# A change to a kernel

A Trainium2 kernel in Tile. Each change is traced through the code before it is run; then its result is given, and at the end why.

## The inputs

From the reference program:

~~~python
D_MODEL = 2048
BATCH = 1
SEQ = 256
DEPTH = 2
GRID_W = 64
EPS = 1e-6
ROPE_THETA = 10000.0
MIX_HALF = D_MODEL // 2
GLA_DV = 128
GLA_DK = GLA_DV // 2
GLA_HEADS = MIX_HALF // GLA_DV
GLA_LOWRANK = 16
GLA_TAU = 16.0
GLA_CHUNK = 64
NA_DH = 128
NA_HEADS = MIX_HALF // NA_DH
NA_KH = 8
NA_KW = 16
SSD_INNER = MIX_HALF
SSD_HEADDIM = 64
SSD_HEADS = SSD_INNER // SSD_HEADDIM
SSD_GROUPS = 2
SSD_STATE = 128
SSD_CONV = 5
SSD_CHUNK = 128
SSD_CONV_DIM = SSD_INNER + 2 * SSD_GROUPS * SSD_STATE
SWA_DH = 128
SWA_HEADS = MIX_HALF // SWA_DH
SWA_KV_HEADS = SWA_HEADS // 4
SWA_WINDOW = 128
SWA_BLOCK = 128
FFN_HIDDEN = -(-8 * D_MODEL // (3 * 256)) * 256
N_EVEN = (DEPTH + 1) // 2
N_ODD = DEPTH // 2
EVEN_SPLITS = (GLA_HEADS * GLA_DK, GLA_HEADS * GLA_DK, GLA_HEADS * GLA_DV, GLA_HEADS * GLA_DV,
               2 * GLA_LOWRANK, NA_HEADS * NA_DH, NA_HEADS * NA_DH, NA_HEADS * NA_DH)
EVEN_IN = sum(EVEN_SPLITS)
EVEN_MIX = GLA_HEADS * GLA_DV + NA_HEADS * NA_DH
def setup_inputs(seed: int = 0) -> dict:
    key = jax.random.key(seed)
    ks = jax.random.split(key, 24)
    f32 = jnp.float32
    def nrm(k, shape, scale):
        return jax.random.normal(k, shape, f32) * scale
    ne, no = N_EVEN, N_ODD
    dt0 = jnp.exp(jax.random.uniform(ks[17], (no, 2, SSD_HEADS), f32,
                                     minval=math.log(1e-3), maxval=math.log(1e-1)))
    return {
        'x': nrm(ks[0], (BATCH, SEQ, D_MODEL), 1.0),
        'norm_gains': 1.0 + nrm(ks[1], (DEPTH, 4, D_MODEL), 0.05),
        'ffn_w_gate': nrm(ks[2], (DEPTH, D_MODEL, FFN_HIDDEN), D_MODEL ** -0.5),
        'ffn_w_up': nrm(ks[3], (DEPTH, D_MODEL, FFN_HIDDEN), D_MODEL ** -0.5),
        'ffn_w_down': nrm(ks[4], (DEPTH, FFN_HIDDEN, D_MODEL), FFN_HIDDEN ** -0.5),
        'even_w_in': nrm(ks[5], (ne, D_MODEL, EVEN_IN), D_MODEL ** -0.5),
        'even_w_out': nrm(ks[6], (ne, EVEN_MIX, D_MODEL), EVEN_MIX ** -0.5),
        'gla_w_decay': nrm(ks[7], (ne, 2, GLA_LOWRANK, GLA_HEADS * GLA_DK), GLA_LOWRANK ** -0.5),
        'gla_b_decay': nrm(ks[8], (ne, 2, GLA_HEADS * GLA_DK), 0.1),
        'gla_norm': 1.0 + nrm(ks[9], (ne, GLA_HEADS * GLA_DV), 0.05),
        'na_rpb': nrm(ks[10], (ne, NA_HEADS, 2 * NA_KH - 1, 2 * NA_KW - 1), 0.1),
        'odd_w_in': nrm(ks[11], (no, D_MODEL, ODD_IN), D_MODEL ** -0.5),
        'odd_w_out': nrm(ks[12], (no, ODD_MIX, D_MODEL), ODD_MIX ** -0.5),
        'ssd_conv_w': nrm(ks[13], (no, SSD_CONV, SSD_CONV_DIM), SSD_CONV ** -0.5),
        'ssd_conv_b': nrm(ks[14], (no, SSD_CONV_DIM), 0.02),
        'ssd_dt_bias': dt0 + jnp.log(-jnp.expm1(-dt0)),
        'ssd_a_log': jnp.log(jax.random.uniform(ks[15], (no, 2, SSD_HEADS), f32, minval=1.0, maxval=16.0)),
        'ssd_d': 1.0 + nrm(ks[16], (no, SSD_HEADS), 0.1),
        'ssd_norm': 1.0 + nrm(ks[18], (no, SSD_INNER), 0.05),
        'swa_sink': nrm(ks[19], (no, SWA_HEADS), 0.5),
    }
def setup_inputs(seed=0):
    import zlib
    import numpy as np
    out = dict(_drawn_inputs(seed))
    spreads = {}
    factors = {'ssd_conv_b': 3.598, 'swa_sink': 29.378}
    for name, (base, spread) in spreads.items():
        noise = np.random.default_rng([zlib.crc32(name.encode()), seed]).standard_normal(out[name].shape)
        drawn = base * np.exp(spread * noise) if base else spread * noise
        out[name] = __import__('jax').numpy.asarray(drawn.astype(out[name].dtype))
    for name, factor in factors.items():
        out[name] = (out[name] * factor).astype(out[name].dtype)
    return out
~~~

## The kernel

This version passes the check below. Parts that the changes do not touch are left out, as marked.

~~~python
from collections import deque
import numpy as np
import concourse.bass as bass
import concourse.tile as tile
from concourse import mybir
F32 = mybir.dt.float32
F32R = mybir.dt.float32r
U8 = mybir.dt.uint8
AF = mybir.ActivationFunctionType
ALU = mybir.AluOpType
AX = mybir.AxisListType
PSUM = bass.MemoryType.PSUM
P = 128
D = 2048
T = 256
# ... lines 16 to 19 left out
CH = 2048
# ... lines 21 to 25 left out
RPW = 64
PREP = 200
TLSIM = True
NORM = 400
RATE0, WIDTH0 = 1.0, 5
RATE1, WIDTH1 = .9, 7
NCHUNK = 306
NQUAD = 72
LHALF = (9, 10, 331, 332)
# ... lines 35 to 46 stand in the diff
    "cc": (("swm", (2, 256)), ("ropet", (2, 2, 128))),
    "cd": (("tri", (2, 128)), ("convw", (12, 5)), ("convb", (12,)), ("dtb", (1,)),
           ("alog", (1,)), ("dskip", (8,)), ("sink", (8,)), ("snT", (8,))),
}
def constants():
    i = np.arange(P)
    lv = np.zeros((P, len(LVLS) + 1, P), np.float32)
    for j, h in enumerate(LVLS):
        blk, half = i // (2 * h), (i // h) % 2
        lv[:, j] = (blk[:, None] == blk[None, :]) & (half[:, None] != half[None, :])
# ... lines 57 to 64 left out
    half = 64
    inv = (np.float32(10000.0) ** (-np.arange(half, dtype=np.float32) / np.float32(half))).astype(np.float32)
# ... lines 67 to 70 left out
    tri = np.zeros((P, 2, P), np.float32)
    tri[:, 0] = 0.25 * (i[None, :] >= i[:, None])
    tri[:, 1] = 0.25 * (i[None, :] <= i[:, None])
    return {"ident": np.eye(P, dtype=np.float32), "lv": lv, "nawin": nawin,
            "swm": swmask, "ropet": rope, "tri": tri}
class Trunk:
    def __init__(self, tc, dr, out, stage=99):
        self.tc, self.nc, self.dr, self.out, self.stage = tc, tc.nc, dr, out, stage
        self.plan = []
# ... lines 80 to 86 stand in the diff
        self.n = 0
        self.pinned = {}
# ... lines 89 to 95 stand in the diff
        return f"{s}_{self.n}"
    def slot(self, shape, dt=F32, nm="s4"):
        return self.s4.tile(shape, dt, tag="s4", name=self.nm(nm))
    def tmp(self, shape, dt=F32, nm="t2"):
        return self.t2.tile(shape, dt, tag="t2", name=self.nm(nm))
    def mtmp(self, shape, dt=F32, nm="t2m"):
        return self.t2m.tile(shape, dt, tag="t2m", name=self.nm(nm))
    def small(self, shape, nm="sm", tag="sm"):
        return self.smp.tile(shape, F32, tag=tag, name=self.nm(nm))
    def mx(self, shape=(P, 512), nm="mx"):
        return self.pmx.tile(list(shape), F32, tag="mx", name=self.nm(nm))
    def spawn(self, gen):
        self.bg.append(gen)
    def step(self):
        for g in self.bg[:self.width]:
            if next(g, self) is self:
                self.bg.remove(g)
    def tick(self, n=1.0):
        self.credit += n * self.rate
        while self.credit >= 1.0:
            self.credit -= 1.0
            self.step()
# ... lines 118 to 136 stand in the diff
            self.prep()
        n = 2 if kind == "A" else 8
        return [tuple(v.rearrange("p (k n) -> p k n", k=n) for v in self.ready.popleft()) for _ in range(2)]
    def prep(self):
        while len(self.early) < 4 and self.nraw < 2 * NCHUNK:
            self.load_half()
        if not self.early:
            return
        self.nready += 1
        f = self.lhalf if self.nready in LHALF else self.halves if self.nready > FINE else self.quarters
        self.ready.append(f(self.early.popleft()))
    def lhalf(self, src):
        nc = self.nc
        with self.tc.high_priority(offset=PREP):
            hi = self.whi.tile([P, 1024], F32R, tag="whi", name=self.nm("whi"))
            self.pin(nc.scalar.copy(hi, src))
# ... lines 153 to 158 stand in the diff
            hi = self.whi.tile([P, 1024], F32R, tag="whi", name=self.nm("whi"))
            lo = self.wlo.tile([P, 1024], F32R, tag="wlo", name=self.nm("wlo"))
# ... lines 161 to 174 stand in the diff
        while len(self.pending) > self.lag:
            self.pending.popleft()()
    def flush(self):
        while self.pending:
            self.pending.popleft()()
    def unit_a(self, chunks, xk, evac, loose=None):
        nc = self.nc
        last = len(chunks) - 1
        ps = {}
        def part(t, ci, w, kt0, half):
            if ci == 0 and half == 0:
                ps[t] = self.pacc.tile([P, 512], F32, tag="acc", name=self.nm("acc"))
            for k in (2 * half, 2 * half + 1):
                wh, wl = w[half]
                xh, xl = xk(kt0 + k, t)
                s, e = ci == 0 and k == 0, ci == last and k == 3
                self.pin(nc.tensor.matmul(ps[t], xh, wh[:, k % 2], start=s, stop=False))
                self.pin(nc.tensor.matmul(ps[t], xh, wl[:, k % 2], start=False, stop=False))
                self.pin(nc.tensor.matmul(ps[t], xl, wh[:, k % 2], start=False, stop=e))
# ... lines 194 to 199 stand in the diff
            w = self.chunk("A", name, idx, k0, n0)
            if self.tight and (loose is None or ci < loose):
                for half in range(2):
                    part(0, ci, w, kt0, half)
                    part(1, ci, w, kt0, half)
# ... lines 205 to 212 stand in the diff
    def unit_b2(self, name, n0, xt):
        nc = self.nc
        self.flush()
        w = self.chunk("B", name, 0, 0, n0)
        ps = self.pacc.tile([P, 2, T], F32, tag="acc", name=self.nm("acc2"))
        for kt in range(16):
            wh, wl = w[kt // 8]
            wide = lambda s, e: nc.tensor.matmul(ps, wh[:, kt % 8], self.joined(kt, xt), start=s, stop=e)
            if kt < 15:
                wide(kt == 0, False)
            nc.tensor.matmul(ps[:, 0], wl[:, kt % 8], xt[0][kt // 4][:, kt % 4, :], start=False, stop=False)
# ... lines 224 to 227 left out
        t = self.tmp([P, T], nm="half")
        nc.scalar.copy(t, ps[:, 1])
        nc.vector.tensor_add(t, ps[:, 0], t)
        return t
    def unit_l(self, name, n0, xt, out, row):
        nc = self.nc
        self.flush()
        w = self.chunk("L", name, 0, 0, n0)
        ps = self.pacc.tile([P, 2, T], F32, tag="acc", name=self.nm("accl"))
# ... lines 237 to 241 left out
        nc.scalar.copy(t[:, 0], ps[0:48, 1])
        nc.scalar.copy(t[:, 1], ps[64:112, 0])
# ... lines 244 to 246 left out
    def unit_b(self, name, idx, n0, xt, kind="B"):
        nc = self.nc
        self.flush()
        w = self.chunk(kind, name, idx, 0, n0)
        ps = self.pacc.tile([P, T], F32, tag="acc", name=self.nm("accb"))
        for kt in range(16):
            wh, wl = w[kt // 8]
            xh, xl = xt[0][kt // 4][:, kt % 4, :], xt[1][kt // 4][:, kt % 4, :]
            nc.tensor.matmul(ps, wh[:, kt % 8], xh, start=kt == 0, stop=False)
            nc.tensor.matmul(ps, wh[:, kt % 8], xl, start=False, stop=False)
            nc.tensor.matmul(ps, wl[:, kt % 8], xh, start=False, stop=kt == 15)
# ... lines 258 to 260 left out
    def new_xt(self, n=4, nm="xt"):
        return ([self.slot([P, 4, T], F32R, nm + "h") for _ in range(n)],
                [self.slot([P, 4, T], F32R, nm + "l") for _ in range(n)])
    @staticmethod
    def xk(xt):
        def f(kt, t):
            sl = slice(t * P, (t + 1) * P)
            return xt[0][kt // 4][:, kt % 4, sl], xt[1][kt // 4][:, kt % 4, sl]
        return f
    def split(self, ps, hi, lo, gcol=None, tmp=None):
        nc = self.nc
        if gcol is not None:
            t = (tmp or self.tmp)([P, 4, P], nm="gx")
            nc.vector.tensor_tensor(out=t, in0=ps, in1=gcol.unsqueeze(2).broadcast_to([P, 4, P]), op=ALU.mult)
            ps = t
        nc.scalar.copy(hi, ps)
        nc.vector.tensor_sub(lo, ps, hi.bitcast(F32))
    def pin(self, ins):
        eng = ins.ins.engine
        if str(eng).split(".")[-1] in self.pinning:
            if eng in self.pinned:
                self.tc.add_manual_dep(ins.ins, self.pinned[eng], mybir.DependencyInfo(
                    mybir.DependencyClass.NoSync, mybir.DependencyReason.DATA), reason="order")
            self.pinned[eng] = ins.ins.name
        return ins
    def transpose4(self, src):
        ps = self.mx([P, 4, P], "tp")
        for j in range(4):
            self.pin(self.nc.tensor.transpose(ps[:, j, :], src[:, j * P:(j + 1) * P], self.ident))
        return ps
    def rstd(self, ssp, n, dim, out, eps=EPS):
        nc = self.nc
        if n > 1:
            s = self.small([P, 1], "ss")
            nc.vector.reduce_sum(out=s, in_=ssp, axis=AX.X)
        else:
            s = ssp
        m = self.small([P, 1], "ms")
        nc.vector.tensor_scalar(out=m, in0=s, scalar1=1.0 / dim, scalar2=eps, op0=ALU.mult, op1=ALU.add)
        nc.gpsimd.tensor_tensor(out=out, in0=m, in1=self.mhalf, op=ALU.pow)
    def sumsq(self, src, acc, scale=1.0):
        j = self.junk.tile([P, 512], mybir.dt.bfloat16, tag="junk", name=self.nm("sq"))
        return self.nc.scalar.activation(j, src, AF.Square, scale=scale, accum_out=acc)
    def begin_norm(self, li, gi):
        nc = self.nc
        xt = ([None] * 4, [None] * 4, [None] * 4)
# ... lines 307 to 312 stand in the diff
                xt[0][j], xt[1][j] = xt[2][j][:, 0], xt[2][j][:, 1]
            if j == 0:
                ssp[t] = self.small([P, 4], "nss", "nss")
                rs[t] = self.keep.tile([P, 1], F32, tag="nrs", bufs=4, name=self.nm("nrs"))
            sl = slice(t * P, (t + 1) * P)
            hi, lo = xt[0][j][:, :, sl], xt[1][j][:, :, sl]
            with self.tc.high_priority(offset=NORM):
# ... lines 320 to 344 stand in the diff
        row = self.keep.tile([P, T], F32, tag="rstdB", bufs=1, name=self.nm("rstdB"))
        ps = self.mx([P, T], "rb")
        for t in range(2):
            dg = self.tmp([P, P], nm="dg")
            nc.vector.tensor_scalar(out=dg, in0=self.ident, scalar1=rs[t], scalar2=None, op0=ALU.mult)
            nc.tensor.matmul(ps[:, t * P:(t + 1) * P], self.ones[:, 0:P], dg, start=True, stop=True)
        nc.vector.tensor_copy(row, ps)
        return row
    def post(self, li, gi, nseg, after, f=None, before=None):
        nc = self.nc
        given = f is not None
        f = f or [[None, None], [None, None]]
        gb = [None] * 4
        ssp = [self.small([P, 4], "pss", "pss") for _ in range(2)]
        rs = [self.small([P, 1], "prs", "prs") for _ in range(2)]
        prod = [[None] * 4, [None] * 4]
        state = {"si": 0}
        def reload():
            self.x = [[None, None], [None, None]]
            for t in range(2):
                for j in range(2):
                    self.load_x(t, j, nc.gpsimd)
        def seg(mk, xk):
            si = state["si"]
            state["si"] += 1
            last = si == nseg - 1
            if last:
                if before is None:
                    reload()
                for n in range(4):
                    gb[n] = self.mtmp([P, 512], nm="gb")
                    self.tc.keep_in_program_order(nc.gpsimd.dma_start(
                        out=gb[n], in_=self.dr["norm_gains"][li, gi, n * 512:(n + 1) * 512].partition_broadcast(P)))
            def add(t, ps, n, pin=False):
                if f[t][n // 2] is None:
                    f[t][n // 2] = self.slot([P, 1024], nm="f")
                d = f[t][n // 2][:, (n % 2) * 512:(n % 2) * 512 + 512]
                if si == 0 and not given:
                    nc.scalar.copy(d, ps)
                else:
                    i = nc.vector.tensor_add(d, d, ps)
                    if pin:
                        self.pin(i)
                return d
            live = {}
            def run(prog):
                for c in prog.split():
                    if c == "p":
                        self.prep()
                        continue
                    if c == "q":
                        self.pending.popleft()()
                        continue
                    t, j = int(c[0].islower()), int(c[1])
                    if c[0] not in "Xx":
                        if live[t, j] is not None:
                            next(live[t, j], None)
                        continue
                    s2 = slice((j % 2) * 512, (j % 2) * 512 + 512)
                    xs, d = self.x[t][j // 2][:, s2], prod[t][j]
                    with self.tc.high_priority(offset=NORM):
                        self.pin(nc.vector.scalar_tensor_tensor(out=xs, in0=d, scalar=rs[t], in1=xs,
                                                                op0=ALU.mult, op1=ALU.add))
                        live[t, j] = after(t, j, xs)
            for n in range(4):
                def evac(t, ps, n=n):
                    if not last:
                        return add(t, ps, n)
                    if n == 3 and t == 0:
                        self.prep()
                        self.pinning = ("PE", "DVE")
                    with self.tc.high_priority(offset=NORM):
                        d = add(t, ps, n, n == 3)
                        self.sumsq(d, ssp[t][:, n:n + 1], D ** -0.5)
                        if n == 2:
                            nc.vector.reduce_sum(out=rs[t], in_=ssp[t][:, 0:3], axis=AX.X)
                            nc.vector.tensor_scalar_add(rs[t], rs[t], EPS)
                        if n == 3:
                            nc.scalar.activation(ssp[t][:, 3:4], ssp[t][:, 3:4], AF.Identity, bias=rs[t])
                            nc.gpsimd.tensor_tensor(out=rs[t], in0=ssp[t][:, 3:4], in1=self.mhalf, op=ALU.pow)
                        p = prod[t][n] = d if n < 3 else self.tmp([P, 512], nm="pg")
                        i = (nc.gpsimd if n < 2 - t else nc.vector).tensor_mul(out=p, in0=d, in1=gb[n])
                        if n == 3:
                            self.pin(i)
                    if n == 3 and t == 0:
                        self.pinning = ("PE",)
                        self.pending.popleft()()
                        self.pending.popleft()()
                        self.pinning = ("PE", "DVE")
                if before is not None:
# ... lines 435 to 437 left out
                if last and n == 2:
                    self.pinned = {}
                    self.pinning = ("PE",)
                self.unit_a(mk(n), xk, evac, len(mk(n)) - 1 if n == 1 else None)
            if last:
                run(PROG[0])
                assert not self.pending
                def end():
                    run(PROG[2])
                    self.pinning = ()
                self.pending.extend((lambda: run(PROG[1]), lambda: None, end, lambda: None))
        return seg
    def ffn(self, li, norm, after):
        nc = self.nc
        xt, rs, _ = norm
        xk = self.xk(xt)
        def gate_up(b, take):
# ... lines 455 to 458 left out
            def ev_up(t, ps):
                h = self.tmp([P, 512], nm="h")
                nc.vector.scalar_tensor_tensor(out=h, in0=ps, scalar=rs[t], in1=sg[t], op0=ALU.mult, op1=ALU.mult)
                take(t, self.transpose4(h))
            self.unit_a([("ffn_w_gate", li, 512 * c, 512 * b, 4 * c) for c in range(4)], xk, ev_gate)
            self.unit_a([("ffn_w_up", li, 512 * c, 512 * b, 4 * c) for c in range(4)], xk, ev_up)
        f = [[self.slot([P, 1024], nm="f") for _ in range(2)] for _ in range(2)] + [self.slot([P, 1024], nm="fu")]
        self.rate, self.width = 1.0, 1
        for pi, pair in enumerate(PAIRS):
            self.squeue.extend((li, b, n) for p in COLS[pi] for b, n in (
# ... lines 469 to 522 left out
    def combos(self, h, whole):
# ... lines 524 to 529 left out
        def part(key, src):
            hi, lo = out[key]
# ... lines 532 to 538 left out
        put("t1", d)
        e = self.tmp([P, 4, P], nm="sd")
        nc.vector.tensor_sub(e, d, h[0, 0])
        put("t2", e)
# ... lines 543 to 547 left out
        put("t3", k)
# ... lines 549 to 552 left out
    def quads(self, li, pair, cols, ops, f, first):
        nc = self.nc
        for _ in range(SETTLE):
            yield
        for p in cols:
            n0, n1 = 2 * p, 2 * p + 1
            raw = {}
            def add(dst, src):
                with self.tc.high_priority(offset=PREP):
                    for a, b in zip(dst, src):
# ... lines 563 to 565 left out
            def form(key):
                if key == "t1":
                    add(r(0, n0), r(0, n1))
                if key == "t2":
                    add(r(0, n0), r(1, n1))
                    add(r(0, n1), r(1, n1))
                if key == "t4":
                    add(r(0, n0), r(1, n0))
                return {"b11": r(0, n0), "t1": r(0, n0), "t2": r(0, n0), "b22": r(1, n1) if key == "b22" else None,
                        "t3": r(0, n1), "b21": r(1, n0) if key == "b21" else None, "t4": r(0, n0)}[key]
            order = ("b11", "t1", "t2", "b22", "t3", "b21", "t4")
            ready = deque()
            def prep():
                for key in order:
                    w = form(key)
                    for i in range(2):
                        ready.append(self.halves(w[i]))
                        if i == 1 and key in ("b22", "t3", "t4"):
                            self.sload()
                        if key == "t4" and i == 0:
                            self.sload()
                        yield
            ahead = prep()
# ... lines 589 to 591 left out
            into = {"b11": ((c(0, n0), 1, True), (u, 1, True)), "t1": ((c(0, n1), 1, True), (c(1, n1), 1, True)),
                    "t2": ((u, 1, False),), "b22": ((c(0, n1), 1, False),),
                    "t3": ((c(1, n0), 1, True), (c(1, n1), -1, False)),
                    "b21": ((c(0, n0), 1, False),), "t4": ((c(1, n0), 1, False),)}
            for _ in range(AHEAD):
                next(ahead, None)
            for key in order:
                ps = self.mx([P, 512], "sq")
                x = ops[key]
                for i in range(2):
                    next(ahead, None)
                    wh, wl = (v.rearrange("p (k n) -> p k n", k=2) for v in ready.popleft())
                    for k in range(2):
                        s, e = i == 0 and k == 0, i == 1 and k == 1
                        xh, xl = x[0][:, 2 * i + k], x[1][:, 2 * i + k]
                        nc.tensor.matmul(ps, xh, wh[:, k], start=s, stop=False)
                        nc.tensor.matmul(ps, xh, wl[:, k], start=False, stop=False)
                        nc.tensor.matmul(ps, xl, wh[:, k], start=False, stop=e)
                    if i == 0:
                        yield
                for d, sign, new in into[key]:
                    if first and new:
                        nc.scalar.copy(d, ps)
# ... lines 615 to 617 left out
    def load_x(self, t, j, eng, half=None):
        if not half:
            self.x[t][j] = self.slot([P, 1024], nm="x")
        a, b = (0, 1024) if half is None else (512 * half, 512 * half + 512)
        with self.tc.high_priority():
            self.tc.keep_in_program_order(eng.dma_start(
                out=self.x[t][j][:, a:b], in_=self.xsrc[t][:, j * 1024 + a:j * 1024 + b]))
    def load_const(self, key, eng):
        parts = CONST_PARTS[key]
        n = sum(int(np.prod(p[1])) for p in parts)
        k = self.const.tile([P, n], F32, name=key) if key == "ca" else self.slot([P, n], nm=key)
        self.tc.keep_in_program_order(eng.dma_start(out=k, in_=self.dr[key]))
        c = 0
        for name, shape in parts:
# ... lines 632 to 636 left out
            elif len(shape) == 3:
                v = v.rearrange("p (a b c) -> p a b c", a=shape[0], b=shape[1])
            setattr(self, name, v)
    def setup(self, ctx):
        nc, tc, dr = self.nc, self.tc, self.dr
# ... lines 642 to 645 left out
        self.raw = pool("raw", 5)
        self.whi = pool("whi", 7)
        self.wlo = pool("wlo", 7)
        self.s4 = pool("s4", 18)
        self.s8 = pool("s8", 4)
        self.t2 = pool("t2", 4)
        self.t2m = pool("t2m", 6)
        self.junk = pool("junk", 1)
        self.pacc = pool("pacc", 4, space=PSUM)
        self.pmx = pool("pmx", 4, space=PSUM)
        self.dram = pool("dram", 1, space=bass.MemoryType.DRAM)
        self.xsrc = [self.dr["x"][t * P:(t + 1) * P] for t in range(2)]
        self.mhalf = self.const.tile([P, 1], F32, name="mhalf")
# ... lines 659 to 675 stand in the diff
        nc = self.nc
        if c is None:
            nc.vector.tensor_mul(out, ps, row)
        else:
            nc.vector.scalar_tensor_tensor(out=out, in0=ps, scalar=c, in1=row, op0=ALU.mult, op1=ALU.mult)
    def nat_unit(self, name, n0, key, silu2=False):
        rs, nc = self.in_rs, self.nc
        dst = []
        def evac(t, ps):
            if t == 0:
                dst.append(self.slot([P, 2, 512], nm=key))
            o = dst[0][:, t]
            nc.scalar.activation(o, ps, AF.Copy, scale=rs[t])
            if silu2:
                th = self.tmp([P, 512], nm="th")
                nc.scalar.activation(th, o, AF.Tanh, scale=0.5)
                nc.vector.scalar_tensor_tensor(out=o, in0=th, scalar=1.0, in1=o, op0=ALU.add, op1=ALU.mult)
            if t == 1:
                self.have[key] = dst[0]
        self.unit_a([(name, 0, 512 * c, n0, 4 * c) for c in range(4)], self.xk(self.in_xt), evac)
    def need(self, *keys):
        while any(k not in self.have for k in keys):
            yield
    def out_seg(self, seg, name, mix, ks, keys):
        self.until(lambda: all(k in self.have for k in keys))
        seg(lambda n: [(name, 0, 512 * q, 512 * n, 4 * q) for q in ks], self.xk(mix))
# ... lines 702 to 704 left out
    def even_mixers(self, norm, after):
        nc = self.nc
        self.have = {}
        self.in_xt, self.in_rs, _ = norm
# ... lines 709 to 718 left out
        nc.gpsimd.dma_start(out=lv, in_=self.dr["lv"])
# ... lines 720 to 724 left out
        for half in range(2):
            self.spawn(self.gla(half, lrT, mix))
        for half in range(2):
            t = self.slot([P, 2, 2, T], nm="gqk")
            for j in range(2):
                c0 = (2 * half + j) * P
                self.mul_row(t[:, 1, j], self.unit_b2(w, 512 + c0, xt), row)
                self.mul_row(t[:, 0, j], self.unit_b2(w, c0, xt), row, 0.125)
            self.have[f"qk{half}"] = t
# ... lines 734 to 753 left out
    def gla(self, half, lrT, mix):
        b = yield from self.gla_decay(half, lrT)
        yield from self.need(f"qk{half}")
        at, cr = yield from self.gla_attn(half, self.have[f"qk{half}"], b)
        yield from self.need(f"gv{half}", f"sg{half}")
        yield from self.gla_out(half, at, cr, self.have[f"gv{half}"], self.have[f"sg{half}"], mix)
        self.have[f"gla{half}"] = True
    def gla_decay(self, half, lrT):
# ... lines 762 to 764 left out
        for d in range(2):
            ps = self.mx([P, 2, T], "gz")
            for j in range(2):
                hp = 2 * half + j
                r = slice(32 * d, 32 * d + 16)
# ... lines 770 to 780 left out
        nc.vector.tensor_tensor_scan(b[:, 0], self.restart, m[:, 0], 0.0, ALU.mult, ALU.add)
        nc.vector.tensor_tensor_scan(b[:, 1][:, ::-1], self.restart, m[:, 1][:, ::-1], 0.0, ALU.mult, ALU.add)
        yield
        return b
    def gla_scores(self, e):
        res = [self.mx([P, 2, 2, P], "gs") for _ in range(2)]
        for tt in range(2):
            for j in range(2):
                c = j * T + tt * P
                for i in range(2):
                    r = slice(64 * i, 64 * i + 64)
# ... lines 792 to 799 left out
    def gla_attn(self, half, qk, b):
        nc = self.nc
        qkf = qk.rearrange("p a j t -> p a (j t)")
        at = self.slot([P, 2, 4, P], nm="gat")
# ... lines 804 to 829 left out
        for i, ps in enumerate(self.gla_scores(e)):
# ... lines 831 to 882 left out
    def na_head(self, u, h, nq, nk, mix):
# ... lines 884 to 886 left out
        src = bass.AP(tensor=rp.tensor, offset=rp.offset + 5 * RPW + 16 + 15 - (P - 1),
                      ap=[[1, P], [RPW, 6], [1, GRID]])
        self.tc.keep_in_program_order(nc.gpsimd.dma_start(out=b, in_=src))
# ... lines 890 to 906 left out
        ps = self.mx([P, 2, T], "as")
        sc = self.mtmp([P, 2, T], nm="sc")
        mxv = self.small([P, 2], "mxv", "mxv")
        nm = self.small([P, 2], "nmx", "mxv")
# ... lines 911 to 930 left out
        for _ in range(AY):
# ... lines 932 to 966 left out
    def odd_mixers(self, norm, after):
        nc = self.nc
        self.have, self.acs = {}, {}
        self.in_xt, self.in_rs, _ = norm
        xt, rs, w = self.in_xt, self.in_rs, "odd_w_in"
        mix = ([None] * 4, [None] * 4)
        xk = self.xk(xt)
# ... lines 974 to 992 left out
        ssp = self.small([P, 2, 2], "yss", "yss")
# ... lines 994 to 1025 left out
        ps = self.unit_b("odd_w_in", 0, 1024 + c * P, xt)
# ... lines 1027 to 1102 left out
    def ac_rows(self, k):
# ... lines 1104 to 1106 left out
        self.tc.keep_in_program_order(self.nc.gpsimd.dma_start(
            out=self.acs[k], in_=self.have["dt"][0][2 * k:2 * k + 2].partition_broadcast(P)))
    def ssd_cb(self, bc):
        nc = self.nc
        ps = self.mx([P, 2, T], "cb")
# ... lines 1112 to 1114 left out
        l0, l1 = slice(0, P), slice(P, T)
        up, lo = self.tri[:, 0], self.tri[:, 1]
        nc.vector.tensor_mul(x[:, 0], ps[:, 0, l0], up)
        nc.scalar.mul(x[:, 1], ps[:, 0, l1], 0.25)
        nc.vector.tensor_mul(x[:, 2], ps[:, 0, l0], lo)
        nc.vector.tensor_mul(x[:, 3], ps[:, 1, l1], up)
        nc.scalar.mul(x[:, 4], ps[:, 1, l0], 0.25)
        nc.vector.tensor_mul(x[:, 5], ps[:, 1, l1], lo)
        return x
    def ssd(self, g, bc, ssp):
# ... lines 1125 to 1133 left out
        parts = ((0, 256, 0, 0, 0), (256, 384, 1, 0, 0), (384, 512, 0, P, 1), (512, 768, 1, 0, 1))
        for c in range(4):
# ... lines 1136 to 1139 left out
            for i in range(2):
# ... lines 1141 to 1143 left out
                for c0, c1, d, l0, mt in parts:
                    r = 32 * d + h
                    nc.vector.tensor_scalar(out=s[:, c0:c1], in0=pb[:, d, l0:l0 + c1 - c0],
                                            scalar1=nat[:, mt, r:r + 1], scalar2=0.0, op0=ALU.subtract, op1=ALU.min)
                nc.scalar.activation(s, s, AF.Exp)
                yield
                for q, (c0, c1, d, l0, mt) in enumerate(parts):
                    r = 32 * d + h
                    if q in PSTT:
                        nc.gpsimd.tensor_scalar(out=s[:, c0:c1], in0=s[:, c0:c1], scalar1=nat[:, 2 + mt, r:r + 1],
                                                scalar2=None, op0=ALU.mult)
                        if q == PSTT[-1]:
                            e = slice(parts[PSTT[0]][0], c1)
                            nc.gpsimd.tensor_mul(out=s[:, e], in0=s[:, e], in1=cbf[:, e])
                    else:
                        nc.vector.scalar_tensor_tensor(out=s[:, c0:c1], in0=s[:, c0:c1], scalar=nat[:, 2 + mt, r:r + 1],
                                                       in1=cbf[:, c0:c1], op0=ALU.mult, op1=ALU.mult)
                sb = s.rearrange("p (b c) -> p b c", b=6)
                (nc.gpsimd if PADD else nc.vector).tensor_add(out=sb[:, 0:6:5], in0=sb[:, 0:6:5], in1=sb[:, 2:4])
                both.append(s)
# ... lines 1164 to 1166 left out
            yp = self.mx([P, T], "yp")
            for mt in range(2):
                for i in range(2):
                    r = slice(64 * i, 64 * i + 64)
# ... lines 1171 to 1173 left out
            if y is None:
                y = self.slot([P, 4, T], nm="y")
            nc.vector.scalar_tensor_tensor(out=y[:, c], in0=xT[:, c], scalar=self.dskip[:, 4 * g + c:4 * g + c + 1],
                                           in1=yp, op0=ALU.mult, op1=ALU.add)
# ... lines 1178 to 1181 left out
        for b in range(2):
            cs = slice(2 * b, 2 * b + 2)
            tp = self.mx([P, 2, T], "zT")
# ... lines 1185 to 1192 left out
        ps = self.mx([P, 2], "yss")
# ... lines 1194 to 1196 left out
        nc.vector.tensor_copy(ssp[:, :, g], ps)
        self.have[f"y{g}"] = y
        yield
    def ssd_out(self, ssp, mix):
# ... lines 1201 to 1204 left out
        rs = [self.small([P, 1], "yrs", "yrs") for _ in range(2)]
        for t in range(2):
            self.rstd(ssp[:, t], 2, 1024, rs[t], 16.0 * EPS)
        yield
        row = self.rstd_rows(rs)
        for _ in range(SY):
            yield
        for g in range(2):
            y = self.have[f"y{g}"]
            for b in range(2):
                cs = slice(2 * b, 2 * b + 2)
                for c in (2 * b, 2 * b + 1):
                    nc.vector.scalar_tensor_tensor(out=y[:, c], in0=y[:, c], scalar=self.snT[:, 4 * g + c:4 * g + c + 1],
                                                   in1=row, op0=ALU.mult, op1=ALU.mult)
                nc.scalar.copy(mix[0][g][:, cs], y[:, cs])
                nc.vector.tensor_sub(mix[1][g][:, cs], y[:, cs], mix[0][g][:, cs].bitcast(F32))
                yield
        self.have["ssd"] = True
    def run(self, ctx):
        nc = self.nc
# ... lines 1225 to 1257 stand in the diff
            keep = [self.dram.tile([P, D], F32, name=f"{name}{t}") for t in range(2)]
            def take(t, j, xs):
                nc.gpsimd.dma_start(out=keep[t][:, j * 512:(j + 1) * 512], in_=xs)
                self.xsrc[t] = keep[t]
                return piece(t, j, xs)
            return take
        for li in range(2):
            mid = self.begin_norm(li, 2)
            end = self.stage == 2 * li + 1
            (self.even_mixers, self.odd_mixers)[li](norm, last if end else saved(f"xm{li}", mid[2]))
# ... lines 1268 to 1270 left out
            norm = None if end else self.begin_norm(1, 0)
            self.ffn(li, mid, last if end else saved(f"xf{li}", norm[2]))
            if end:
                return
def tile_trunk(tc, dr, out, stage=99):
    from contextlib import ExitStack
    with ExitStack() as ctx:
        k = Trunk(tc, dr, out, stage)
        k.run(ctx)
        k.flush()
    return k.plan, k.splan
def pack_chunk(kind, w, k0, n0):
    if kind == "A":
        return w[k0:k0 + 512, n0:n0 + 512].reshape(4, P, 512).transpose(1, 0, 2).reshape(P, CH)
    if kind == "B":
        return w[:, n0:n0 + P].reshape(16, P, P).transpose(1, 0, 2).reshape(P, CH)
    z = np.zeros((16, P, P), w.dtype)
    z[:, :, 0:16] = w[:, n0:n0 + 16].reshape(16, P, 16)
    z[:, :, 32:48] = w[:, n0 + 16:n0 + 32].reshape(16, P, 16)
    return z.transpose(1, 0, 2).reshape(P, CH)
def layouts(a):
# ... lines 1292 to 1307 left out
    for nm, src in (("dtb", "ssd_dt_bias"), ("alog", "ssd_a_log")):
        col = np.zeros((P, 1), a["x"].dtype)
        col[0:16, 0], col[32:48, 0] = a[src][0, 0], a[src][0, 1]
# ... lines 1311 to 1315 left out
    for key, parts in CONST_PARTS.items():
        z[key] = np.concatenate([np.asarray(c[n]).reshape(P, -1) for n, _ in parts], 1)
    return {k: np.ascontiguousarray(v) for k, v in z.items()}
BIG = ("ffn_w_gate", "ffn_w_up", "ffn_w_down", "even_w_in", "even_w_out", "odd_w_in", "odd_w_out")
def build(small, stage=99):
    import concourse.bacc as bacc
    nc = bacc.Bacc("TRN2", target_bir_lowering=False, num_devices=1)
    dr = {k: nc.dram_tensor(k, v.shape, mybir.dt.from_np(v.dtype), kind="ExternalInput").ap() for k, v in small.items()}
    dr["sstream"] = nc.dram_tensor("sstream", (NQUAD, P, CH), F32, kind="ExternalInput").ap()
    dr["wstream"] = nc.dram_tensor("wstream", (NCHUNK, P, CH), F32, kind="ExternalInput").ap()
    out = nc.dram_tensor("y", (T, D), F32, kind="ExternalOutput").ap()
    with tile.TileContext(nc, schedule_with_timeline_sim=TLSIM) as tc:
        plan = tile_trunk(tc, dr, out, stage)
    return nc, plan
def kernel(**inputs):
# ... lines 1331 to 1333 left out
    nc, plan = build(small)
    arrays = dict(small)
    for stream, items in zip(("wstream", "sstream"), plan):
        w = np.zeros((len(items), P, CH), np.float32)
        for c, (kind, name, idx, k0, n0) in enumerate(items):
            w[c] = pack_chunk(kind, a[name][idx], k0, n0)
# ... lines 1340 to 1342 left out
~~~

## The check

Each version is built for the chip and then run in the instruction-level simulator with its race detector on. The run must end, and the outputs must be finite and agree with the reference within bounds. A version can fail by a data race, a semaphore race, a deadlock, NaN or inf, wrong values, a read of memory that it has not written, or a refusal by the build. The simulator fills memory that was never written with NaN and refuses most reads of bytes that still belong to an earlier tile. Tile gives a tile its slot at its first write; tiles of one tag take their slots in the order in which the code first writes them, while other ready work may be reordered; a deadlock over slots is found when the kernel is built.

## Change 1, to the kernel above

~~~diff
--- before.py
+++ after.py
@@ -35,12 +35,12 @@
 AHEAD, SETTLE = 2, 4
 ENDRATE = .75
 LAG = 2
-FINE = 2
 PSTT, PADD, PY, AY = (1, 2), True, True, 1
 SY = 2
 PROG = ("X0 X1 p p X2 X3 p T0 q G0 T1 q q G1 T2 p L0 L1 q p T3 G2 L2 x0 G3 x1 p x2 x3 L3",
         "", "t0 t1 g0 l0 g1 t2 l1 g2 t3 l2 g3 l3")
-START = ("w w w T0 w w G0 p L0 t0 T1", "g0 l0 p", "G1 L1 t1", "g1 l1 p T2", "p G2 L2 t2", "g2 l2 T3", "G3 L3 t3", "g3 l3")
+FINE = 2
+START = ("w w w w T0 G0 L0 p +a t0 +b G0 L0 g0 l0 p g0 l0 +a T1 +b -a -b t1 -a -b G1 L1 p G1 L1 +a +b g1 l1 p g1 l1 +a T2 +b -a -b t2 -a -b G2 L2 p s G2 L2 +a +b g2 l2 p s g2 l2 +a T3 +b -a -b t3 -a -b G3 L3 p s G3 L3 +a +b g3 l3 p s g3 l3 +a +b -a -b S -a -b")
 CONST_PARTS = {
     "ca": (("ident", (128,)), ("gT", (4, 16))),
     "cb": (("wdec", (512,)), ("bdec", (2, 4)), ("gnT", (8,)), ("nawin", (64,))),
@@ -80,7 +80,7 @@
         self.pending = deque()
         self.bg = []
         self.early = deque()
-        self.hooks, self.mid = deque(), deque()
+        self.script, self.later = None, deque()
         self.lag = 2 * LAG
         self.nraw = 0
         self.rate, self.width, self.credit = 1.0, 3, 0.0
@@ -89,7 +89,6 @@
         self.pinning = ()
         self.ready = deque()
         self.tight, self.nready = False, 0
-        self.later = []
         self.splan, self.sraw, self.squeue = [], {}, deque()
     def nm(self, s):
         self.n += 1
@@ -118,19 +117,15 @@
     def until(self, cond):
         while not cond():
             self.step()
-    def load_half(self, parts=1):
+    def load_half(self):
+        c = slice(self.nraw % 2 * 1024, self.nraw % 2 * 1024 + 1024)
         with self.tc.high_priority():
             raw = self.raw.tile([P, 1024], F32, tag="raw", name=self.nm("raw"))
-            n = 1024 // parts
-            for i in range(parts):
-                c = self.nraw % 2 * 1024 + i * n
-                self.tc.keep_in_program_order(self.nc.sync.dma_start(
-                    out=raw[:, i * n:(i + 1) * n], in_=self.dr["wstream"][self.nraw // 2][:, c:c + n]))
+            self.tc.keep_in_program_order(
+                self.nc.sync.dma_start(out=raw, in_=self.dr["wstream"][self.nraw // 2][:, c]))
         self.nraw += 1
         self.early.append(raw)
     def chunk(self, kind, name, idx, k0, n0):
-        if self.hooks and len(self.plan) == self.hooks[0][0]:
-            self.hooks.popleft()[1]()
         assert (2 * len(self.plan) + 1 in LHALF) == (kind == "L"), len(self.plan)
         self.plan.append((kind, name, idx, k0, n0))
         while len(self.ready) < 2:
@@ -153,6 +148,14 @@
             k, r = (v.rearrange("p (k n) -> p k n", k=8) for v in (hi, src))
             self.pin(nc.vector.tensor_sub(k[:, :, 64:112], r[:, :, 0:48], k[:, :, 0:48].bitcast(F32)))
         return hi, hi
+    def halves(self, src):
+        nc = self.nc
+        with self.tc.high_priority(offset=PREP):
+            hi = self.whi.tile([P, 1024], F32R, tag="whi", name=self.nm("whi"))
+            self.pin(nc.scalar.copy(hi, src))
+            lo = self.wlo.tile([P, 1024], F32R, tag="wlo", name=self.nm("wlo"))
+            self.pin(nc.vector.tensor_sub(lo, src, hi.bitcast(F32)))
+        return hi, lo
     def quarters(self, src):
         nc = self.nc
         with self.tc.high_priority(offset=PREP):
@@ -161,14 +164,6 @@
             for c in (slice(0, 512), slice(512, 1024)):
                 self.pin(nc.scalar.copy(hi[:, c], src[:, c]))
                 self.pin(nc.vector.tensor_sub(lo[:, c], src[:, c], hi[:, c].bitcast(F32)))
-        return hi, lo
-    def halves(self, src):
-        nc = self.nc
-        with self.tc.high_priority(offset=PREP):
-            hi = self.whi.tile([P, 1024], F32R, tag="whi", name=self.nm("whi"))
-            self.pin(nc.scalar.copy(hi, src))
-            lo = self.wlo.tile([P, 1024], F32R, tag="wlo", name=self.nm("wlo"))
-            self.pin(nc.vector.tensor_sub(lo, src, hi.bitcast(F32)))
         return hi, lo
     def push(self, *f):
         self.pending.extend(f)
@@ -194,6 +189,33 @@
             if ci == last and half:
                 evac(t, ps[t])
             self.tick(0.5)
+        if self.script:
+            w, at = {}, [0, 0]
+            def go(t, what):
+                ci, half = divmod(at[t], 2)
+                name, idx, k0, n0, kt0 = chunks[ci]
+                if (ci, half) not in w:
+                    if not half:
+                        self.plan.append(("A", name, idx, k0, n0))
+                    while not self.ready:
+                        self.prep()
+                    w[ci, half] = [v.rearrange("p (k n) -> p k n", k=2) for v in self.ready.popleft()]
+                wh, wl = w[ci, half]
+                if what == "a" and not at[t]:
+                    ps[t] = self.pacc.tile([P, 512], F32, tag="acc", name=self.nm("acc"))
+                for i in range(2 if what == "a" else 1):
+                    for k in range(2):
+                        x = xk(kt0 + 2 * half + k, t)
+                        self.pin(nc.tensor.matmul(ps[t], x[i], (wh if what == "a" else wl)[:, k],
+                                                  start=what == "a" and at[t] == i == k == 0,
+                                                  stop=what == "b" and at[t] == 2 * last + 1 and k == 1))
+                if what == "b":
+                    at[t] += 1
+                    if at[t] == 2 * len(chunks):
+                        evac(t, ps[t])
+            script, self.script = self.script, None
+            script(go)
+            return
         if self.tight:
             self.flush()
         for ci, (name, idx, k0, n0, kt0) in enumerate(chunks):
@@ -205,8 +227,6 @@
                 continue
             for half in range(2):
                 part(0, ci, w, kt0, half)
-                if self.mid:
-                    self.mid.popleft()()
             self.push(*(lambda h=h, ci=ci, w=w, kt0=kt0: part(1, ci, w, kt0, h) for h in range(2)))
     def joined(self, kt, xt):
         return xt[2][kt // 4][:, :, kt % 4, :]
@@ -307,6 +327,9 @@
         rs = [None, None]
         ssp = [None, None]
         gain = self.gT[:, li * 2 + gi // 2]
+        def low(hi, lo, ps, g, k):
+            self.pin(nc.vector.scalar_tensor_tensor(out=lo[:, k], in0=ps[:, k], scalar=g[k], in1=hi[:, k].bitcast(F32),
+                                                    op0=ALU.mult, op1=ALU.subtract))
         def piece(t, j, src):
             if xt[0][j] is None:
                 xt[2][j] = self.s8.tile([P, 2, 4, T], F32R, tag="s8", name=self.nm("xt"))
@@ -320,25 +343,31 @@
                 ps = self.transpose4(src)
             yield
             g = [gain[:, 4 * j + k:4 * j + k + 1] for k in range(4)]
-            with self.tc.high_priority(offset=NORM):
-                for k in range(4):
-                    if k > 1 and t == j == 0 and self.later is not None:
-                        self.pin(nc.vector.tensor_scalar(out=hi[:, k], in0=ps[:, k], scalar1=g[k], scalar2=None, op0=ALU.mult))
-                    else:
-                        self.pin(nc.scalar.mul(hi[:, k], ps[:, k], g[k]))
-            yield
-            with self.tc.high_priority(offset=NORM):
-                for k in range(4):
-                    self.pin(nc.vector.scalar_tensor_tensor(out=lo[:, k], in0=ps[:, k], scalar=g[k], in1=hi[:, k].bitcast(F32),
-                                                            op0=ALU.mult, op1=ALU.subtract))
             def sums():
-                self.sumsq(src, ssp[t][:, j:j + 1])
+                self.pin(self.sumsq(src, ssp[t][:, j:j + 1]))
                 if j == 3:
                     self.rstd(ssp[t], 4, D, rs[t])
-            if self.later is None:
+            steps = (range(4),)
+            if self.later is not None:
+                steps = range(2), range(2, 4)
+                self.later.append(sums)
+            for ks in steps:
+                with self.tc.high_priority(offset=NORM):
+                    for k in ks:
+                        self.pin(nc.scalar.mul(hi[:, k], ps[:, k], g[k]))
+                yield
+                if len(steps) == 1:
+                    continue
+                with self.tc.high_priority(offset=NORM):
+                    for k in ks:
+                        low(hi, lo, ps, g, k)
+                if ks[0] == 0:
+                    yield
+            if len(steps) == 1:
+                with self.tc.high_priority(offset=NORM):
+                    for k in range(4):
+                        low(hi, lo, ps, g, k)
                 sums()
-            else:
-                self.later.append(sums)
         return xt, rs, piece
     def rstd_rows(self, rs):
         nc = self.nc
@@ -659,17 +688,13 @@
         nc.gpsimd.memset(self.mhalf, -0.5)
         self.load_const("ca", nc.sync)
         self.x = [[None, None], [None, None]]
-        self.load_x(0, 0, nc.sync, 0)
-        self.load_half(2)
-        self.load_half(2)
-        self.load_x(1, 0, nc.sync, 0)
-        self.load_x(0, 0, nc.sync, 1)
-        self.load_half()
-        self.load_half()
-        self.load_x(1, 0, nc.sync, 1)
         for half in range(2):
             for t in range(2):
-                self.load_x(t, 1, nc.sync, half)
+                self.load_x(t, 0, nc.scalar, half)
+        for _ in range(4):
+            self.load_half()
+        self.load_x(0, 1, nc.sync)
+        self.load_x(1, 1, nc.sync)
         self.ones = self.const.tile([P, T], F32, name="ones")
         nc.vector.memset(self.ones, 1.0)
     def mul_row(self, out, ps, row, c=None):
@@ -1225,33 +1250,30 @@
         self.setup(ctx)
         norm = self.begin_norm(0, 0)
         live = {}
-        warm = self.mx([P, T], "warm")
-        def run(prog):
-            for c in prog.split():
+        def script(go):
+            warm = self.mx([P, T], "warm")
+            self.pinned, self.pinning = {}, ("Activation", "DVE", "PE")
+            for c in START.split():
                 if c == "p":
                     self.prep()
-                    continue
-                if c == "w":
+                elif c == "w":
                     self.pin(nc.tensor.matmul(warm, self.ones[:, 0:P], self.ones, start=True, stop=True))
-                    continue
-                t, j = int(c[0].islower()), int(c[1])
-                if (t, j) not in live:
-                    live[t, j] = norm[2](t, j, self.x[t][j // 2][:, (j % 2) * 512:(j % 2) * 512 + 512])
-                next(live[t, j], None)
-        self.pinned, self.pinning = {}, ("Activation", "PE")
-        run(START[0])
-        self.lag = 0
-        self.mid.extend(lambda p=p: run(p) for p in START[1:])
-        def full():
-            self.lag = 2 * LAG
+                elif c == "s":
+                    self.later.popleft()()
+                elif c == "S":
+                    self.pinning = ("PE",)
+                    while self.later:
+                        self.later.popleft()()
+                    self.later = None
+                elif c[0] in "+-":
+                    go(int(c[0] == "-"), c[1])
+                else:
+                    t, j = int(c[0].islower()), int(c[1])
+                    if (t, j) not in live:
+                        live[t, j] = norm[2](t, j, self.x[t][j // 2][:, (j % 2) * 512:(j % 2) * 512 + 512])
+                    next(live[t, j], None)
             self.pinning = ()
-        def sums():
-            for f in self.later:
-                f()
-            self.later = None
-        final = self.mid.pop()
-        self.mid.append(lambda: (final(), sums()))
-        self.hooks.append((4, full))
+        self.script = script
         def last(t, j, xs):
             nc.sync.dma_start(out=self.out[t * P:(t + 1) * P, j * 512:(j + 1) * 512], in_=xs)
         def saved(name, piece):
~~~

### Trace

1. The hunks in order.
- Constants: `FINE` moves; `START` becomes one parenthesised string, split into tokens.
- `__init__`: `hooks` and `mid` go; `script` comes; `later` becomes a deque.
- `load_half`: one DMA per half, tag `raw` (5 slots), no `parts`; `chunk` loses its hook.
- `halves` only moves above `quarters`.
- `unit_a`: a scripted branch with `go`, tag `acc`, whi/wlo halves; the `mid` pop goes.
- `begin_norm`: `low` is new; the piece splits into k 0..1 and 2..3 while `later` is not None; `sumsq` is pinned.
- `setup`: x column half 0 comes by `nc.scalar` DMA, then four weight halves and x half 1 on sync.
- `run`: a `script` closure interprets `START`, allocates `warm` (tag `mx`), sets the pinning, and runs the statistics at `s` and `S`.

2. Does the string type break the parser? `("w w ... -a -b")` has no comma, so it is a string and `START.split()` gives tokens. All tokens are w, p, s, S, +a, +b, -a, -b or a letter from TGLtgl with a digit. The branch `c[0] in "+-"` comes before the digit parse. Closed.

3. The x loads. `load_x(t, 0, nc.scalar, half)` with half=0 passes `if not half` and allocates a `[P, 1024]` slot for each t; half=1 reuses it and writes columns 512..1023. `load_x(0, 1, nc.sync)` has half None, allocates and loads all 1024 columns. All four x tiles are complete under their names before any token reads them. The DMAs use separate queues, but the transposes read tiles that Tile tracks, so their waits are generated.

4. Weight halves. Setup loads four, so `nraw`=4 and `early`=4. The first `p` pops one. The second `p` finds 3, loads raw number 5 into the fifth slot, and pops. The third loads raw number 6 into the slot freed by the first `quarters` or `halves`. The script has eight `p`, one ahead of each new `(ci, half)` used by `+`; `-` reuses `w[ci, half]`. whi/wlo have 7 slots: half 0 is last read by the first `-a -b`, well before an eighth tile at `p` number 8. At its end `nready`=8 and `plan` has 4 entries, so the next two preps are 9 and 10, which match `LHALF` and the assert in `chunk`. Closed.

5. Piece stages. With `later` a deque, the calls are: transposes, yield; muls k 0..1, yield; low k 0..1, yield; muls k 2..3, yield; low k 2..3, end. That is T G L G L, and `START` holds each of these for every t and j. With `later` None, `steps` has length 1: transposes, four muls, then four lows and `sums`. That is three calls, as `post` programs use T G L. Closed.

6. Operands against matmuls. First trip: `T0 G0 L0 p +a` does kt 0 and 1 for t=0, both written by then. Next, `G0 L0` completes kt 2 and 3 before the second `+a`. For t=1, `g0 l0 p g0 l0` comes before its first `-a`. Middle trip: `G2 L2 p s G2 L2 +a +b` has at[0]=4, ci=2, kt 8 and 9, j=2, ready. Last: the eighth `+a` is at[0]=7, kt 14 and 15, after `G3 L3 p s G3 L3`. `a` computes xh·wh and xl·wh; `b` computes xh·wl, so all three products are present. `start` is true only for at=0, i=0, k=0, and `stop` only at at=7, k=1. Each t has its own bank, so the two groups can interleave without clearing each other's bits.

7. `mx` slots: `warm`, T0, t0 and T1 fill four. t1 takes the slot of `warm`, which has no reader and is freed after its matmuls. The slots of T0, t0 and T1 are freed by their lows, pinned earlier in program order than the tokens that need them. `ones` is memset in setup on vector, before the `w` tokens. No cycle shows.

8. Now the statistics. `evac` runs inside `go` when `at[t] == 2 * len(chunks)`, which is 8. Question: are `rs[0]` and `rs[1]` written by then? `rs[t]` is written only by `self.rstd(ssp[t], 4, D, rs[t])` in `sums` for j=3. `later` receives entries at the second call of each piece, in the order (0,0), (1,0), (0,1), (1,1), (0,2), (1,2), (0,3), (1,3). The four `s` tokens stand before the second `G2`, `g2`, `G3` and `g3` calls, and pop the first four entries. The remaining four, with both j=3 ones, are run only by `S`.

9. Where is `S`? The tail is `g3 l3 +a +b -a -b S -a -b`. Counting `+b`: after p number 1, after T1, after p number 3, after T2, after p number 5, after T3, after the second `G3 L3`, and this one: eight. So `evac(0, ps[0])` is emitted here, before `S`. For t=1, the `-b` before `S` is the seventh and the one after is the eighth, so `evac(1)` comes after `rstd` of both. Only t=0 is early.

10. Does this evac read `rs[0]`? The first unit stands in lines 709 to 718, left out. `LHALF` fixes chunk 4 as kind L, so the four chunks before it are one kind-A unit on `even_w_in`. The printed routine for such a unit is `nat_unit`, whose evac does `nc.scalar.activation(o, ps, AF.Copy, scale=rs[t])` with `rs = self.in_rs`, the same list. The previous version supports that need: its seventh `mid` entry ran `final(), sums()` before the last half of t=0, so both statistics preceded `evac(0)`.

11. Can the dependency tracking repair it? Tile tracks accesses in program order. The read of `rs[0]`, a `keep` tile with tag `nrs`, precedes its only write, the Pool `pow` in `rstd`. There is no earlier write to wait on; the later write can only become a write-after-read. The tile gets its slot at its first write, which comes after this read. So the scale operand has no defined producer: unwritten SBUF or a tile without a slot.

12. The other new access, the pinned `sumsq`, writes `ssp` column j in emission order and its reader `rstd` follows; it adds no fault.

13. Weighing: everything in the weight and PSUM order holds. The token order places the t=0 evacuation before the statistic it scales with, on every schedule. The forecast is a read of never-written memory, `rs[0]`. The remaining doubt is whether the omitted first unit uses `nat_unit`, and whether the build or the simulator reports it.

Verdict before the run: it reads memory that it has not written, or goes out of bounds (chance of passing: 11 in 100).

### Result

The version read memory that it had not written, or went out of bounds.

~~~text
RuntimeError: Attempt to read data for sbuf tensor nrs_12_129 (id: 19) accessed memory that's uninitialized
~~~

## Trying a fix

Steps 8 to 11 found this fault: `nrs_12` in the message is `rs[0]`, the statistic tile that the first `T0` token names, and the read likely belongs to `evac(0, ps[0])`. The repair puts `S` before the eighth `+b`; the eighth `-b` already follows it.

~~~diff
--- before.py
+++ after.py
@@ -41,5 +41,5 @@
         "", "t0 t1 g0 l0 g1 t2 l1 g2 t3 l2 g3 l3")
 FINE = 2
-START = ("w w w w T0 G0 L0 p +a t0 +b G0 L0 g0 l0 p g0 l0 +a T1 +b -a -b t1 -a -b G1 L1 p G1 L1 +a +b g1 l1 p g1 l1 +a T2 +b -a -b t2 -a -b G2 L2 p s G2 L2 +a +b g2 l2 p s g2 l2 +a T3 +b -a -b t3 -a -b G3 L3 p s G3 L3 +a +b g3 l3 p s g3 l3 +a +b -a -b S -a -b")
+START = ("w w w w T0 G0 L0 p +a t0 +b G0 L0 g0 l0 p g0 l0 +a T1 +b -a -b t1 -a -b G1 L1 p G1 L1 +a +b g1 l1 p g1 l1 +a T2 +b -a -b t2 -a -b G2 L2 p s G2 L2 +a +b g2 l2 p s g2 l2 +a T3 +b -a -b t3 -a -b G3 L3 p s G3 L3 +a +b g3 l3 p s g3 l3 +a S +b -a -b -a -b")
 CONST_PARTS = {
     "ca": (("ident", (128,)), ("gT", (4, 16))),
~~~

At the moved `S` all eight pieces have queued their `sums`, so both `rstd` calls write `rs` before either `evac` is emitted. No `p` or piece token follows `S`, so the earlier change of `pinning` and `later = None` touch only matmuls still pinned on PE. No tile is added. What remains is a second fault behind the stopped run, in the left-out units; that seems small. Chance of passing: 85 in 100.

The patched version passed the check.

The run confirms that placing `S` before the eighth `+b` cures the fault; the patched version was not run on a chip. The printed lines take eleven names before `rs[0]`, which makes it `nrs_12`; the match shows that no left-out line takes one earlier. Only `+b -a -b` changed sides of `S`, and their matmuls do not read `rs`, so the read stands in the `evac` of t=0; that this is the one of `nat_unit` rests on left-out lines. The rest of the change stays. `S` also puts the t=1 statistics ahead of the t=0 evacuation, which in `nat_unit` does not read them; three `s` tokens there would reach the t=0 entry with j=3.

## Why change 1 failed

Tile derives an order from accesses in the sequence in which the code emits them. A read emitted before the only write has nothing to wait for. Before the change, `final(), sums()` ran before the last t=0 half and so put the statistic ahead of its reader. A chip would also be harmed (not run): by the code nothing orders the `pow` write before the read, so stale bytes would scale the t=0 rows.

The trace in hindsight. Step 9 decided it, joined to step 8. Step 10 rested on left-out lines by taking `nat_unit` as the first unit; the message, naming an `nrs` tile, settles that the statistic is read too early, though not which routine reads it. It also settles step 11's alternative: the build finished and the simulator refused the read as uninitialized, so no slotless tile stopped the build. The patched version leaves the order of weights, pieces and matmuls as the change wrote it, and passes.

To carry over. When a change rewrites the order in which the code issues its work, check for each read, such as that of an evacuation's per-row scale, that the write it needs is emitted before it, because Tile only orders a read after writes already emitted.
